# Two modulated transformer blocks with mixed attention and product-key expert layers

A Trainium2 kernel in Tile, and a series of changes to it. Each change is traced through the code, then its result is given.

The kernel runs two blocks over 256 tokens of width 1024, each a mixing stage (attention plus a second branch) followed by `peer`, which scores keys, picks the top 16 and sums gated expert rows. `Stream` brings weights in as `raw` tiles of [128, 2048], splits each half of those whose kind is in `HALVES` into an F32R `hi` and `lo` with ScalarE and VectorE, and hands the pairs to TensorE, where three products per pair rebuild most of the fp32 precision. Modulation vectors are summed on VectorE while weights stream, eight `column` matmuls on a scratch PSUM tile turn each sum into columns, and `finish_mod` adds the bias to them. Products go into the two `mm` slots of `ps_mm`, or into the per-stage PSUM pools, and are read out by ScalarE or VectorE. Tile derives all semaphores from the tile accesses, and the code's own order decides which tile of a tag is written first.

## The inputs

The reference program's inputs, by name, type and shape:

~~~text
x: float32 [1, 256, 1024]
c: float32 [1, 1024]
w_mod: float32 [1, 1024, 6144]
b_mod: float32 [1, 6144]
norm1_g: float32 [1, 1024]
w_in: float32 [1, 1024, 5648]
b_f: float32 [1, 16]
w_pool: float32 [1, 4, 128, 256]
pool_scale: float32 [1, 1024]
w_out: float32 [1, 1024, 1024]
norm2_g: float32 [1, 1024]
peer_w_query: float32 [1, 1024, 2048]
peer_sub_keys: float32 [1, 8, 2, 128, 128]
peer_u: float32 [1, 16384, 1024]
peer_v: float32 [1, 16384, 1024]
final_g: float32 [1024]
c_2: float32 [1, 1024]
w_ada_2: float32 [1, 1024, 6144]
b_ada_2: float32 [1, 6144]
g_mix_2: float32 [1, 1024]
w_in_2: float32 [1, 1024, 5888]
w_sb_o_2: float32 [1, 512, 1024]
w_dil_o_2: float32 [1, 256, 1024]
w_out_2: float32 [1, 1024, 1024]
g_ffn_2: float32 [1, 1024]
w_pq_2: float32 [1, 1024, 2048]
peer_keys_2: float32 [1, 8, 2, 128, 128]
peer_u_2: float32 [1, 16384, 1024]
peer_v_2: float32 [1, 16384, 1024]
g_final_2: float32 [1024]
~~~

## The kernel

This version passes the check below. Parts that the changes do not touch are left out, as marked.

~~~python
from contextlib import ExitStack
import numpy as np
import concourse.bass as bass
import concourse.tile as tile
from concourse import mybir
from concourse._compat import with_exitstack
F32 = mybir.dt.float32
F32R = mybir.dt.float32r
F16 = mybir.dt.float16
U32 = mybir.dt.uint32
AF = mybir.ActivationFunctionType
OP = mybir.AluOpType
AX = mybir.AxisListType
S = 256
D = 1024
NK = D // 128
EPS = 1e-6
NEG = -1e30
LOWEST = -3.0e38
GSCALE = 2.0 ** 14
RAW_BUFS = 3
SPLIT_BUFS = 3
AHEAD = 24
SLOT_PAIRS = 32 + AHEAD
GT = 8
LIVE = 4
EARLY = 1.5
FIRST = 36
EXTRA = 2
WW = 2.5
WHOLE = (18,)
# ... lines 32 to 34 left out
LAG = 2
RATE1 = 2
RATE2 = 2
HOLD = {(0, 3), (0, 4), (1, 1), (1, 0), (1, 2), (1, 3), (1, 4)}
# ... lines 39 to 41 left out
COLS = ["c", "c_2", "norm1_g", "norm2_g", "pool_scale", "g_mix_2", "g_ffn_2"]
def _offsets(sizes):
    out, o = {}, 0
    for k, n in sizes.items():
        out[k] = (o, o + n)
        o += n
    return out, o
HALVES = {
# ... lines 50 to 55 left out
class Stream:
    def __init__(self, nc, raw_pool, split_pool):
# ... lines 58 to 64 left out
        self.ready, self.vecs = [], []
    def widen(self, pool, n, end):
        self.wide_pool, self.wide, self.start, self.end = pool, n, self.made, end
    def ahead(self, most=9):
        while len(self.ready) < min(most, SPLIT_BUFS - 1 + (self.wide if self.cur < self.end else 0)):
            self.process()
    def add(self, ap, kind):
        self.units.append((ap, kind))
    def load(self):
        while self.loaded < len(self.units):
# ... lines 75 to 80 left out
            else:
                raw = self.raw_pool.tile([128, 2048], F32, name="raw", tag="raw")
# ... lines 83 to 85 left out
    def finish(self, i):
        self.finished.add(i)
        self.raws.pop(i)
        while self.done in self.finished:
            self.done += 1
        self.load()
    def vec(self):
        if self.vecs:
            i, gen = self.vecs[0]
            if next(gen, None) is None:
                self.vecs.pop(0)
                self.finish(i)
    def process(self, later=False):
        while self.cur >= self.loaded:
            self.vec()
        kind = self.units[self.cur][1]
        raw = self.raws[self.cur]
        if callable(kind):
            self.vecs.append((self.cur, kind(raw)))
            self.cur += 1
            return
        if kind == "whole":
            self.ready.append((self.cur, raw))
            self.cur += 1
            return
        pattern, sizes = HALVES[kind]
        src = raw.rearrange(pattern, **sizes)[:, self.part]
        pool = self.other.get((self.cur, self.part), self.split_pool)
        if self.cur < self.end and (self.made - self.start) % (SPLIT_BUFS + self.wide) < self.wide:
            pool = self.wide_pool
        self.made += 1
        hi = pool.tile([128, 1024], F32R, name="hi", tag="hi")
        lo = pool.tile([128, 1024], F32R, name="lo", tag="lo")
        hi, lo = (t.rearrange("p (k e) -> p k e", k=sizes["k"]) for t in (hi, lo))
        self.nc.scalar.activation(hi, src, AF.Copy)
        def rest():
            self.nc.vector.tensor_sub(lo, src, hi.bitcast(F32))
            self.ready.append((hi, lo))
            self.part += 1
            if self.part == 2:
                self.part = 0
                self.cur += 1
                self.finish(self.cur - 1)
        return rest if later else rest()
    def fill(self, n):
        while len(self.ready) < n and self.cur < len(self.units):
            self.process()
        while self.cur < self.loaded and callable(self.units[self.cur][1]):
            self.process()
    def settle(self):
        while self.vecs:
            self.vec()
    def take(self):
        self.fill(1)
        return self.ready.pop(0)
    def half(self):
        cur = self.take()
        self.fill(SPLIT_BUFS - 1)
        self.vec()
        return cur
class Weave:
    def __init__(self, rate):
        self.rate, self.now, self.tasks = rate, 0, []
    def add(self, gen):
        self.tasks.append([self.now + 1, gen])
    def tick(self, rate=None):
        self.now += 1
        left = rate or self.rate
        for t in list(self.tasks):
            if left and t[0] <= self.now:
                left -= 1
                wait = next(t[1], 0)
                if wait:
                    t[0] = self.now + wait
                else:
                    self.tasks.remove(t)
    def drain(self):
        while self.tasks:
            self.tick(1)
# ... lines 165 to 193 left out
):
    nc = tc.nc
    V, A, PE, GP = nc.vector, nc.scalar, nc.tensor, nc.gpsimd
    PSUM = bass.MemoryType.PSUM
    keep = ctx.enter_context(tc.tile_pool(name="keep", bufs=1))
    raw_pool = ctx.enter_context(tc.tile_pool(name="raws", bufs=RAW_BUFS))
    split_pool = ctx.enter_context(tc.tile_pool(name="splits", bufs=SPLIT_BUFS))
    ps_mm = ctx.enter_context(tc.tile_pool(name="ps_mm", bufs=2, space=PSUM))
    ctx.enter_context(tc.manual_schedule())
    st = Stream(nc, raw_pool, split_pool)
    def gap(pool, name, nbytes):
        pool.tile([128, nbytes // 4], F32, name=name)
    xpool = [ctx.enter_context(ExitStack())]
    def open_x():
        xpool[0] = ExitStack()
        p = xpool[0].enter_context(tc.tile_pool(name="xp", bufs=1, side="right"))
        return p.tile([128, 2, D], F32, name="xs")
    hpool = ctx.enter_context(tc.tile_pool(name="hp", bufs=1, side="right"))
    hT = (hpool.tile([128, NK, S], F32R, name="hhi"), hpool.tile([128, NK, S], F32R, name="hlo"))
    gap(hpool, "hgap", 96)
    dram = ctx.enter_context(tc.tile_pool(name="spill", bufs=1, space=bass.MemoryType.DRAM))
    x_spill = [dram.tile([128, 2, D], F32, name=f"x_spill{b}") for b in range(2)]
    xs = open_x()
    ncol = 8 * len(COLS) + 96
    colt = keep.tile([128, ncol], F32, name="colt")
    nc.scalar.dma_start(colt, cols)
    col = {n: colt[:, 8 * i:8 * i + 8] for i, n in enumerate(COLS)}
    bias = [colt[:, 8 * len(COLS) + 48 * b:8 * len(COLS) + 48 * b + 48] for b in range(2)]
    bft = keep.tile([16, 1], F32, name="bft")
    nc.scalar.dma_start(bft, b_f)
    ident = keep.tile([128, 128], F32, name="ident")
    nc.scalar.dma_start(ident, cst1[:, 0:128])
    ones = keep.tile([128, 128], F32, name="ones")
    V.memset(ones, 1.0)
    epst = keep.tile([128, 1], F32, name="epst")
    V.memset(epst, EPS)
    iota = keep.tile([128, 128], F16, name="iota")
    GP.iota(iota, pattern=[[1, 128]], base=0, channel_multiplier=0,
            allow_small_or_imprecise_dtypes=True)
    silu_c = keep.tile([128, 8], F32, name="silu_c")
    A.activation(silu_c, col["c_2"], AF.Silu)
    A.preload_act_table_set("natural_log_exp_and_others")
    modc = [keep.tile([128, 6, 8], F32, name=f"modc{b}") for b in range(2)]
    mod_acc = {}
    pending = []
    users = {}
    def mm_scratch():
        return ps_mm.tile([128, 512], F32, name="mm", tag="mm")
    scratch = [mm_scratch]
    def macc_of(pool, tag):
        return lambda: pool.tile([128, D], F32, name=tag, tag=tag)
    places = {"keep": macc_of(keep, "macc")}
    def column(t, ps, blocks):
        for e in blocks:
            PE.matmul(ps[:, e:e + 1], lhsT=t[:, e * 128:(e + 1) * 128], rhs=ones[:, 0:1],
                      start=True, stop=True)
    def finish_mod(b, j, t, ps):
        if ps is None:
            ps = scratch[0]()
            column(t, ps, range(8))
        def rest():
            dst = modc[b][:, j, :]
            V.tensor_add(dst, ps[:, 0:8], bias[b][:, 8 * j:8 * j + 8])
            if j in (1, 4):
                g = col[("norm1_g", "norm2_g", "g_mix_2", "g_ffn_2")[2 * b + (j == 4)]]
                V.scalar_tensor_tensor(dst, dst, 1.0, g, op0=OP.add, op1=OP.mult)
        return rest
    def finish_next():
        age, bj, t, place, ps = pending.pop(0)
        del users[place]
        return finish_mod(*bj, t, ps)
    def mod_handler(b, j, kp):
        def run(raw):
            if kp == 0:
                free = [p for p in places if p not in users]
                if not free:
                    yield 1
                    yield 1
                    finish_next()()
                    free = [p for p in places if p not in users]
                users[free[0]] = (b, j)
                mod_acc[b, j] = (places[free[0]](), free[0])
            t, place = mod_acc[b, j]
            cv = (col["c"], silu_c)[b]
            w = raw.rearrange("p (k e) -> p k e", k=2)
            parts = 2 if b == 0 and j < 2 and kp == 3 else 1
            ps = scratch[0]() if parts == 2 else None
            for e in range(parts):
                c = slice(e * (D // parts), (e + 1) * (D // parts))
                for k in range(2):
                    sc = cv[:, 2 * kp + k:2 * kp + k + 1]
                    if kp == 0 and k == 0:
                        V.tensor_scalar(t[:, c], w[:, k, c], sc, None, op0=OP.mult)
                    else:
                        V.scalar_tensor_tensor(t[:, c], w[:, k, c], sc, t[:, c], op0=OP.mult, op1=OP.add)
                    if parts == 2 and k:
                        column(t, ps, range(4 * e, 4 * e + 4))
                    if (e, k) != (parts - 1, 1):
                        yield 1
            if kp == 3:
                pending.append([0, (b, j), t, place, ps])
        return run
    def flush(age=3):
        for p in pending:
            p[0] += 1
        while pending and pending[0][0] >= age and (age == 0 or pending[0][1] not in HOLD):
            finish_next()()
    def load_gate(g, b, i):
        for half in range(2):
            ps = scratch[0]()
            spread_rows(g[:, half * 512:(half + 1) * 512], modc[b][:, 2 + 3 * i, 4 * half:4 * half + 4], ps,
                        1.0 / GSCALE if i else 1.0)
            yield 1
# ... lines 307 to 312 left out
    def add_mod(n=1):
        for _ in range(n):
            if mods:
                st.add(*mods.pop(0))
    last_v, first_v, xnext = [], [], []
    def peer_units(u, v, spread):
# ... lines 319 to 321 left out
        nu, nv = 32 + AHEAD, 0
        while nu < 64:
            plan.append(("v", nv))
            plan.append(("u", nu))
# ... lines 326 to 363 left out
    for i in range(4):
        st.add(w_out_2[i], "k8")
    ends.append(len(st.units))
    for i in range(8):
        st.add(w_pq_2[i], "e8")
    spread2 = {i: 1 for i in range(34 + AHEAD, 96 - AHEAD, 3)}
    plan2 = peer_units(peer_u_2, peer_v_2, spread2)
    small = ctx.enter_context(tc.tile_pool(name="small", bufs=2))
    def mm_tile():
        return ps_mm.tile([128, 2, 256], F32, name="mm", tag="mm")
    def passes(hi, lo, ahi, alo):
        return ((hi, ahi), (lo, ahi), (hi, alo))
    kick = [False]
    def mm_et(src, hook=None, tick=None):
        ps = mm_tile()
        if kick[0]:
            kick[0] = False
            for _ in range(4):
                PE.matmul(ps[:, 0, 0:64], lhsT=iota, rhs=iota[:, 0:64], start=True, stop=True)
        for j in range(2):
            hi, lo = st.half()
            for n in range(3):
                for k in range(8):
                    w, h = (hi, src[1]) if n == 2 else ((hi, lo)[n], src[0])
                    PE.matmul(ps[:, j, :], lhsT=w[:, k, :], rhs=h[:, k, :], start=n == 0 and k == 0,
                              stop=n == 2 and k == 7)
                if hook is not None:
                    hook()
            if tick is not None:
                st.ahead()
                tick()
        return ps
    def mm_first(src):
        ps = mm_tile()
        ws = [st.take(), st.take()]
        st.fill(1)
        for j in range(2):
            for k in range(8):
                for i in range(2):
                    PE.matmul(ps[:, j, :], lhsT=ws[j][i][:, k, :], rhs=src[0][:, k, :],
                              start=j == k == i == 0, stop=False, skip_group_check=True)
        for j in range(2):
            for k in range(8):
                PE.matmul(ps[:, j, :], lhsT=ws[j][0][:, k, :], rhs=src[1][:, k, :], start=False, stop=k == 7,
                          skip_group_check=True)
        return ps
# ... lines 410 to 418 left out
    def mm_te(src, tick=None):
        ps = mm_tile()
        for p in range(2):
            hi, lo = st.half()
            for tt in range(2):
                i = 0
                for w, h in passes(hi, lo, src[0], src[1]):
                    for k in range(4):
                        PE.matmul(ps[:, tt, :], lhsT=h[:, 4 * p + k, tt * 128:(tt + 1) * 128], rhs=w[:, k, :],
                                  start=p == 0 and tt == 0 and i == 0, stop=p == 1 and i == 11,
                                  skip_group_check=True)
                        i += 1
            if tick is not None:
                st.ahead()
                tick()
        return ps
    def rsqrt_seed(parts, base):
        r = small.tile([128, 2], F32, name="rstd", tag="rstd")[:, 0:len(parts)]
        for i, p in enumerate(parts):
            A.activation(r[:, i:i + 1], p, AF.Ln, bias=base[:, i:i + 1])
        A.activation(r, r, AF.Exp, scale=-0.5)
        return r
    def rsqrt_polish(r, v):
        n = r.shape[1]
        t = small.tile([128, 2], F32, name="rt", tag="rt")[:, 0:n]
# ... lines 444 to 449 left out
    def rsqrt_start(parts, base, v):
        return rsqrt_polish(rsqrt_seed(parts, base), v)
    def spread_rows(dst, r, ps, scale=1.0):
        n = r.shape[1]
        for i in range(n):
            PE.transpose(ps[:, i * 128:(i + 1) * 128], r[:, i:i + 1].to_broadcast([128, 128]), ident)
        A.activation(dst, ps[:, 0:128 * n], AF.Copy, scale=scale)
    def modulate(b, which, xT, rb, ubuf, first=None, group=8, mid=None):
        sh, gs = modc[b][:, 3 * which, :], modc[b][:, 3 * which + 1, :]
        us, late = {}, []
        def low(kk):
            V.scalar_tensor_tensor(hT[1][:, kk, :], us[kk], sh[:, kk:kk + 1], hT[0][:, kk, :].bitcast(F32),
                                   op0=OP.add, op1=OP.subtract)
        for g in range(0, 8, group):
            for kk in range(g, g + group):
                if kk % 2 == 0:
                    u = ubuf(kk // 2)
                us[kk] = u[:, kk % 2, :]
                for ps, c in xT(kk):
                    V.scalar_tensor_tensor(us[kk][:, c], ps, gs[:, kk:kk + 1], rb[:, c], op0=OP.mult, op1=OP.mult)
            if first is not None:
                first()
            for kk in range(g, g + group):
                A.activation(hT[0][:, kk, :], us[kk], AF.Identity, bias=sh[:, kk:kk + 1])
                late.append(kk)
            if mid is not None:
                mid(g)
            while late and not (which and g + group < 8):
                low(late.pop(0))
    def split_small(src, hi, lo):
        A.activation(hi, src, AF.Copy)
        V.tensor_sub(lo, src, hi.bitcast(F32))
    def turn(xT, xs, i):
        for k in range(2):
            for tt in range(2):
                kk = 2 * i + k
                PE.transpose(xT[i][:, k, tt * 128:(tt + 1) * 128], xs[:, tt, kk * 128:(kk + 1) * 128], ident)
    def norm_rows(ms, rbt, mid=None):
        base = small.tile([128, 2], F32, name="base", tag="base")
        v = small.tile([128, 2], F32, name="vv", tag="vv")
        V.scalar_tensor_tensor(base, ms[:, 0], EPS, ms[:, 1], op0=OP.add, op1=OP.add)
        V.tensor_add(base, base, ms[:, 2])
        V.tensor_add(v, base, ms[:, 3])
        r = rsqrt_start([ms[:, 3, tt:tt + 1] for tt in range(2)], base, v)
        if mid is not None:
            mid()
        rb = small.tile([128, S], F32, name="rb", tag="rb", bufs=1)
        spread_rows(rb, r, rbt)
        return rb
    def out_proj(b, yT, xs, gt, pool, at, rbt, ubuf):
        ms = small.tile([128, 4, 2], F32, name="pms")
        xT = [at().rearrange("p (k t) -> p k t", k=2) for _ in range(4)]
        tail = []
        for i2 in range(2):
            acc = [mm_tile(), mm_tile()]
            for p in range(2):
                for q in range(2):
# ... lines 507 to 515 left out
                    st.ahead()
                    while tail and p == 0 and q:
                        turn(xT, xs, tail.pop(0))
                    lo_part = st.process(later=True) if i2 and p and not q else None
                    if p == 1:
                        i = 2 * i2 + q
                        c = slice(i * 256, (i + 1) * 256)
                        t = pool.tile([128, 2, 256], F32, name="xadd", tag="xadd", bufs=2)
# ... lines 524 to 528 left out
                        tail.append(i)
                        if lo_part is not None:
                            lo_part()
                        if i == 1:
                            st.settle()
                            A.preload_act_table_set("natural_log_exp_and_others")
        turn(xT, xs, tail[0])
        pending.sort(key=lambda q: q[1] != (b, 4))
        scale = finish_next()
        turn(xT, xs, tail[1])
        rb = norm_rows(ms, rbt, lambda: st.fill(2))
        scale()
        rest = [finish_next() for _ in range(len(pending))]
        modulate(b, 1, lambda kk: [(xT[kk // 2][:, kk % 2, :], slice(0, 256))], rb, ubuf,
                 first=lambda: [r() for r in rest] and rest.clear(), group=4)
    def peer(b, plan, keys_d, gelu, xs):
        with ExitStack() as px:
# ... lines 546 to 549 left out
            def slots(p):
                s = p % SLOT_PAIRS
                return ring[0][:, 2 * s:2 * s + 2, :] if s < 32 else ring[1][:, 2 * s - 64:2 * s - 62, :]
            def settle():
                if state["evac"] is not None:
                    state["evac"]()
                    state["evac"] = None
            def u_unit(hT, hook=None):
                p = state["u"]
                state["u"] += 1
                settle()
                ps = mm_et(hT, hook)
                flush()
                state["evac"] = lambda: A.activation(slots(p), ps, gelu)
            with ExitStack() as rx:
                psp = px.enter_context(tc.tile_pool(name=f"ps_peer{b}", bufs=2, space=PSUM))
                tk = rx.enter_context(tc.tile_pool(name=f"topk{b}", bufs=1))
                wq = rx.enter_context(ExitStack())
                wqp = wq.enter_context(tc.tile_pool(name=f"wq{b}", bufs=1))
                kT = wqp.tile([128, 8, 2, 128], F32, name="kT")
# ... lines 570 to 572 left out
                pp = right.enter_context(tc.tile_pool(name=f"peer{b}", bufs=1, side="right"))
                idx1T = pp.tile([128, S, 2], F16, name="idx1T")
                idx2T = pp.tile([128, S, 2], F16, name="idx2T")
                gT = pp.tile([128, S, 2, 2], F16, name="gT")
                scs = tk.tile([128, 2, 8, 2, 128], F32, name="scs")
                sv = tk.tile([128, 2, 8, 2, 16], F32, name="sv")
                si = tk.tile([128, 2, 8, 2, 16], U32, name="si")
                ts = tk.tile([128, 2, 8, 16], F32, name="ts")
                pi = tk.tile([128, 2, 8, 16], U32, name="pi")
# ... lines 582 to 593 left out
                def topk_task():
                    def lists(tt, h):
                        for p in range(2):
                            rep = tk.tile([128, 128], F32, name="rep", tag="rep", bufs=4)
                            yield from top16(scs[:, tt, h, p, :], rep, sv[:, tt, h, p, :], si[:, tt, h, p, :], 200)
                        cand = tk.tile([128, 16, 16], F32, name="cand", tag="cand", bufs=3)
# ... lines 600 to 602 left out
                        rep = tk.tile([128, 256], F32, name="rep2", tag="rep2", bufs=3)
                        yield from top16(cand.rearrange("p a b -> p (a b)"), rep, ts[:, tt, h, :],
                                         pi[:, tt, h, :], 340)
                    for tt in range(2):
                        waiting, live = list(range(8)), []
                        while waiting or live:
                            while len(live) < 2 and waiting and have[0] > waiting[0]:
                                live.append(lists(tt, waiting.pop(0)))
                            if not live:
                                yield None
# ... lines 613 to 618 left out
                        ex = tk.tile([128, 8, 16], F32, name="ex", tag="ex", bufs=2)
                        V.tensor_sub(ex, ts[:, tt], ts[:, tt, :, 0:1].to_broadcast([128, 8, 16]))
                        bcs, ivs, pus = [], [], []
                        for p in range(2):
                            pu = tk.tile([128, 128], U32, name="pu", tag="pu", bufs=2)
                            pf = tk.tile([128, 128, 2], F16, name="pf", tag="pf", bufs=2)
# ... lines 625 to 629 left out
                            iv = tk.tile([128, 8, 16], F16, name="iv", tag="iv", bufs=2)
# ... lines 631 to 638 left out
                        for p in range(2):
                            pf, iv = bcs[p]
                            eq = tk.tile([128, 128, 16], F16, name="eq", tag="eq", bufs=2)
                            V.tensor_tensor(eq.rearrange("p t (j x) -> p t j x", x=2),
                                            pf[:, :, None, :].to_broadcast([128, 128, 8, 2]),
                                            iota[:, 0:16].rearrange("p (j x) -> p j x", x=2)[:, None].to_broadcast(
                                                [128, 128, 8, 2]), op=OP.is_equal)
                            yield 1150
# ... lines 647 to 652 left out
                            ii = tk.tile([128, 128], F32, name="ii", tag="ii", bufs=2)
                            V.tensor_add(ii, eq[:, :, 0], eq[:, :, 1])
                            ivs.append(ii)
                        sm = tk.tile([128, 8], F32, name="sm", tag="sm", bufs=2)
# ... lines 657 to 660 left out
                        ps3 = psp.tile([128, 4, 128], F32, name="g", tag="g")
                        for i, src in enumerate([ivs[0], ivs[1], ex.rearrange("p a b -> p (a b)")]):
                            PE.transpose(ps3[:, i, :], src, ident)
                        kick[0] = True
# ... lines 665 to 673 left out
                def run_task(budget):
                    while budget > 0:
                        r = next(task, "end")
                        if r is None or r == "end":
                            return r == "end"
                        budget -= r
                    return False
                prev = None
                def score(h, qT):
                    ps = psp.tile([128, 2, 2, 128], F32, name="g", tag="g")
# ... lines 684 to 688 left out
                    kick[0] = True
                    have[0] += 1
                for h in range(8):
                    ps = mm_et(hT) if h else mm_first(hT)
                    flush()
                    if prev is not None:
                        score(*prev)
                    qT = wqp.tile([128, 2, S], F32, name="qT", tag="qT", bufs=2)
# ... lines 697 to 704 left out
                ring[0] = right.enter_context(tc.tile_pool(name=f"ringa{b}", bufs=1, side="right")).tile(
                    [128, 64, S], F32, name="ringa")
                for i in range(31):
                    next(units)
                    u_unit(hT)
                    run_task(2800)
                while not run_task(1e9):
                    pass
            with ExitStack() as gx:
                bx = right.enter_context(ExitStack())
                ring[1] = bx.enter_context(tc.tile_pool(name=f"ringb{b}", bufs=1, side="right")).tile(
                    [128, 2 * AHEAD, S], F32, name="ringb")
                ax = gx.enter_context(ExitStack())
                acc_pool = ax.enter_context(tc.tile_pool(name=f"ps_acc{b}", bufs=1, space=PSUM))
                wk = gx.enter_context(tc.tile_pool(name=f"wk{b}", bufs=2))
                acc = [[acc_pool.tile([128, 512], F32, name=f"acc{tt}{dh}") for dh in range(2)] for tt in range(2)]
                ox = gx.enter_context(ExitStack())
                oh = ox.enter_context(tc.tile_pool(name=f"oh{b}", bufs=2))
                def gate_stages(half):
                    base = 64 * half
                    hot, gps = {}, {}
                    def pairs(ap):
                        return ap.rearrange("p t (j x) -> p t j x", x=2)
                    def lanes(lo, n):
                        return iota[:, lo:lo + n].rearrange("p (j x) -> p j x", x=2)[:, None].to_broadcast(
                            [128, GT, n // 2, 2])
                    def each(ap, n):
                        return ap[:, :, None, :].to_broadcast([128, GT, n // 2, 2])
                    def hots(g):
                        c = slice(g * GT, (g + 1) * GT)
                        b1 = oh.tile([128, GT, 64], F16, name="b1", tag="b1", bufs=1)
                        V.tensor_tensor(pairs(b1), lanes(base, 64), each(idx1T[:, c], 64), op=OP.is_equal)
                        b2 = oh.tile([128, GT, 128], F16, name="b2", tag="b2")
                        V.tensor_tensor(pairs(b2), lanes(0, 128), each(idx2T[:, c], 128), op=OP.is_equal)
                        gg = oh.tile([128, GT, 2, 64], F16, name="gg", tag="gg")
# ... lines 740 to 742 left out
                    def mms(g):
                        b2, gg = hot.pop(g)
                        ps = psp.tile([128, GT, 64], F32, name="g", tag="g")
# ... lines 746 to 767 left out
                def w_split(p):
                    if p >= 64 or p in wready or p in WHOLE:
                        return
                    hi = wk.tile([128, 2, S], F32R, name="whi", tag="whi")
                    lo = wk.tile([128, 2, S], F32R, name="wlo", tag="wlo")
# ... lines 773 to 816 left out
                    def hook(per):
                        state["h"] += 1
                        while state["g"] < min(total, int(state["h"] * total / (per * span))):
                            next(gen, None)
                            state["g"] += 1
# ... lines 822 to 840 left out
                for i in range(30):
                    if i == AHEAD:
                        bx.close()
                        fp = gx.enter_context(tc.tile_pool(name=f"fin{b}", bufs=1))
                        xf = fp.tile([128, 2, D], F32, name="xf")
                        nc.gpsimd.dma_start(xf, x_spill[b])
                        gt = fp.tile([128, D], F32, name="gate")
                        late = load_gate(gt, b, 1)
                        fg = fp.tile([128, D], F32, name="fg")
                        if b:
                            y = fp.tile([128, 2, D], F32, name="y")
# ... lines 852 to 854 left out
                        hold = gx.enter_context(tc.tile_pool(name=f"hold{b}", bufs=3))
# ... lines 856 to 878 left out
                ms = small.tile([128, 2, 2, 2], F32, name="fms")
                sc = small.tile([128, 2, 4], F32, name="fsc")
                scr = fp.tile([128, 512], F32, name="scr")
                xT = {}
                def last_mms(tt, dh):
                    for p, j, (whi, wlo), (vhi, vlo) in held:
                        for n, (w, v) in enumerate(((whi, vhi), (whi, vlo), (wlo, vhi))):
                            PE.matmul(acc[tt][dh], lhsT=w[:, j, tt * 128:(tt + 1) * 128],
                                      rhs=v[:, dh * 512:(dh + 1) * 512], start=False,
                                      stop=p == 63 and j == 1 and n == 2)
                def add_x(tt, dh):
                    c = slice(dh * 512, (dh + 1) * 512)
                    t = fp.tile([128, 512], F32, name="fx", tag="fx", bufs=2)
# ... lines 892 to 898 left out
                def turn_x(tt, dh):
                    xT[tt, dh] = acc_pool.tile([128, 512], F32, name="xT", tag=f"acc{tt}{dh}")
                    for k in range(4):
                        kk = 4 * dh + k
                        PE.transpose(xT[tt, dh][:, k * 128:(k + 1) * 128], xf[:, tt, kk * 128:(kk + 1) * 128], ident)
                order = ((0, 0), (0, 1), (1, 0), (1, 1))
                for tt, dh in order:
# ... lines 906 to 916 left out
                    def scaled(tt, dh):
                        c = slice(dh * 512, (dh + 1) * 512)
                        V.tensor_mul(y[:, tt, c], xf[:, tt, c], fg[:, c])
# ... lines 920 to 926 left out
                    if dh:
                        V.tensor_scalar(base, m[:, 0:1], EPS, None, op0=OP.add)
                        seed = rsqrt_seed([m[:, 1:2]], base)
                    if not tt:
                        scaled(tt, dh)
                    if dh:
# ... lines 933 to 943 left out
                if b == 0:
# ... lines 945 to 951 left out
                    rest = [finish_next()]
                    scale()
                    turn_x(1, 1)
                    r = rsqrt_start([part[:, 0:1], part[:, 1:2]], base, v)
# ... lines 956 to 958 left out
                    rb = small.tile([128, S], F32, name="rb", tag="rb", bufs=1)
                    spread_rows(rb, r, psp.tile([128, 512], F32, name="g", tag="g"))
                    rest += [finish_next() for _ in range(len(pending))]
                    turns = [0, 1]
                    def shift_ready():
                        while rest:
                            rest.pop(0)()
                        if not r1:
                            V.tensor_add(v, v1, ms[:, :, 0, 1])
                    def next_x(g):
                        tt = turns.pop(0)
                        if tt == 0:
                            r1.append(rsqrt_start([ms[:, i, 0, 1:2] for i in range(2)], v1, v))
                        A.activation(xnext[0][:, tt, :], xf[:, tt, :], AF.Copy, scale=r1[0][:, tt:tt + 1])
                    r1 = []
                    modulate(1, 0, lambda kk: [(xT[tt, kk // 4][:, (kk % 4) * 128:(kk % 4 + 1) * 128],
                                                slice(tt * 128, (tt + 1) * 128)) for tt in range(2)], rb,
                             lambda kp: fp.tile([128, 512], F32, name="fx", tag="fx", bufs=2).rearrange(
                                 "p (k t) -> p k t", k=2), first=shift_ready, group=4, mid=next_x)
                else:
                    right.close()
    with ExitStack() as mx:
        pa = mx.enter_context(tc.tile_pool(name="mix1", bufs=1))
        ps = mx.enter_context(tc.tile_pool(name="ps_mix1", bufs=6, space=PSUM))
        off, n1 = _offsets(CST1)
        ct = pa.tile([128, n1 - 128], F32, name="cst1")
        cs = {k: ct[:, a - 128:b - 128] for k, (a, b) in off.items() if a >= 128}
        wf = pa.tile([128, 8, 16], F32, name="wf")
        wp = pa.tile([128, 4, 256], F32, name="wp")
        places["pa"] = macc_of(pa, "macc1")
        def at():
            return ps.tile([128, 512], F32, name="at", tag="at")
        scratch[0] = at
        sga = pa.tile([128, 8, S], F32, name="sga")
        def ubuf(kp):
            return sga[:, 2 * kp:2 * kp + 2, :]
        qT = pa.tile([128, 8, S], F32, name="qT")
        kT = pa.tile([128, 8, S], F32, name="kT")
        vv = pa.tile([128, 2, D], F32, name="vv")
        oT = pa.tile([128, 8, S], F32, name="oT")
# ... lines 999 to 1001 left out
        ms = small.tile([128, 2], F32, name="ms1")
        v = small.tile([128, 2], F32, name="vv", tag="vv")
        base = small.tile([128, 2], F32, name="base", tag="base")
# ... lines 1005 to 1013 left out
        for tt in range(2):
            A.activation(vv[:, tt, :], xs[:, tt, :], AF.Copy, scale=r[:, tt:tt + 1])
        xT = [at().rearrange("p (k t) -> p k t", k=2) for _ in range(4)]
        for i in range(4):
            turn(xT, vv, i)
        for _ in range(4):
            st.process()
            st.settle()
        flush(0)
        sh, gs = modc[0][:, 0, :], modc[0][:, 1, :]
# ... lines 1024 to 1028 left out
        st.fill(1)
# ... lines 1030 to 1043 left out
        wfh = pa.tile([128, 8, 16], F32R, name="wfh")
        wfl = pa.tile([128, 8, 16], F32R, name="wfl")
        gap(pa, "ygap0", 64)
        yh = pa.tile([128, 8, S], F32R, name="yh")
        yl = pa.tile([128, 8, S], F32R, name="yl")
        gap(pa, "ygap1", 64)
        up = pa.tile([128, 4, 16 + S], F32, name="up")
        V.memset(up[:, :, 0:16], 0.0)
        pl = pa.tile([128, 4, S], F32, name="pl")
        lf = pa.tile([128, 2, 16], F32, name="lf")
        f8 = pa.tile([128, 2, 16], F32, name="f8")
        def forget():
            split_small(wf, wfh, wfl)
            yield 1
            p = at()
            i = 0
            for w, h in passes(wfh, wfl, hT[0], hT[1]):
# ... lines 1061 to 1063 left out
            fT = pa.tile([16, S], F32, name="fT")
            A.activation(fT, p[0:16, 0:256], AF.Identity, bias=bft)
            yield 1
            p = at()
            for tt in range(2):
                PE.transpose(p[:, tt * 16:(tt + 1) * 16], fT[:, tt * 128:(tt + 1) * 128], ident[0:16, 0:16])
            f = pa.tile([128, 32], F32, name="fl")
            V.tensor_copy(f, p[:, 0:32])
            e = pa.tile([128, 32], F32, name="fe")
# ... lines 1073 to 1083 left out
        def attn(hp):
            fm = pa.tile([128, 2, 384], F32, name="fm", tag="fm", bufs=1)
# ... lines 1086 to 1099 left out
            pm = pa.tile([128, 2, 384], F32, name="pm", tag="pm", bufs=LIVE)
            m = small.tile([128, 4], F32, name="am", tag="am", bufs=LIVE)
            l = small.tile([128, 4], F32, name="al", tag="al", bufs=LIVE)
# ... lines 1103 to 1127 left out
            pt = pa.tile([128, 2, 384], F32, name="pt", tag="pt", bufs=3)
            for j in range(2):
                p = at()
                PE.transpose(p[:, 0:128], pm[:, j, 256:384], ident)
                PE.transpose(p[:, 128:256], pm[:, j, 0:128], ident)
                PE.transpose(p[:, 256:384], pm[:, j, 128:256], ident)
                if j:
                    A.activation(pt[:, j, :], p[:, 0:384], AF.Copy)
                else:
                    V.tensor_copy(pt[:, j, :], p[:, 0:384])
            yield Y4
            p = at()
            for j in range(2):
                h = 2 * hp + j
                o = p[64 * j:64 * j + 64]
                PE.matmul(o[:, 0:256], lhsT=vv[:, 0, h * 64:(h + 1) * 64], rhs=pt[:, j, 0:256],
                          start=True, stop=False)
                PE.matmul(o[:, 128:256], lhsT=vv[:, 1, h * 64:(h + 1) * 64], rhs=pt[:, j, 256:384],
                          start=False, stop=True)
            A.activation(oT[:, hp, :], p[:, 0:256], AF.Copy)
        def attn_all():
            live = []
            waiting = list(range(8))
            while live or waiting:
                if len(live) < LIVE and waiting and waiting[0] // 2 < have[0]:
                    live.append([0, attn(waiting.pop(0))])
                done = 0
                for t in list(live):
                    t[0] -= 1
                    if t[0] <= 0 and done < RATE1:
                        done += 1
                        t[0] = next(t[1], 0)
                        if not t[0]:
                            live.remove(t)
                yield 1
        def pool_means():
            prev, width = up, 1
            for g in range(4):
                t = pa.tile([128, 4 * (16 + S)], F32, name="win", tag="win", bufs=2).rearrange(
# ... lines 1167 to 1188 left out
        if WIDE1:
            st.widen(mx.enter_context(tc.tile_pool(name="wide1", bufs=WIDE1)), WIDE1, ends[0])
        weave = Weave(4)
        weave.add(forget())
        for n in names1:
# ... lines 1194 to 1212 left out
            else:
                sg = pa.tile([128, 2, S], F32, name="sgb", tag="xadd", bufs=2)
# ... lines 1215 to 1218 left out
                if i == 0:
                    gate = pa.tile([128, 4 * (16 + S)], F32, name="gate", tag="win", bufs=2)[:, 0:D]
                    weave.add(load_gate(gate, 0, 0))
        assert not weave.tasks
        out_proj(0, (yh, yl), xs, gate, pa, at, at()[:, 0:256], ubuf)
        scratch[0] = mm_scratch
    places = {"keep": places["keep"]}
    peer(0, plan1, keys, AF.Gelu, xs)
    with ExitStack() as mx:
        xs = xnext[0]
        pa = mx.enter_context(tc.tile_pool(name="mix2", bufs=1))
        ps = mx.enter_context(tc.tile_pool(name="ps_mix2", bufs=4, space=PSUM))
        psz = mx.enter_context(tc.tile_pool(name="ps_z2", bufs=1, space=PSUM))
        off, n2 = _offsets(CST2)
        ct = pa.tile([128, n2 - 128], F32, name="cst2")
        nc.gpsimd.dma_start(ct, cst2[:, 128:n2])
        cs = {k: ct[:, a - 128:b - 128] for k, (a, b) in off.items() if a >= 128}
        nones = pa.tile([128, 128], F32, name="nones")
        GP.memset(nones, -1.0)
        sqT = pa.tile([128, 4, S], F32, name="sqT")
        skT = pa.tile([128, 4, S], F32, name="skT")
        svv = pa.tile([128, 2, 512], F32, name="svv")
        dqT = pa.tile([128, 6, S], F32, name="dqT")
        dkT = pa.tile([128, 6, S], F32, name="dkT")
        dvv = pa.tile([128, 3, 2, 256], F32, name="dvv")
        sga = pa.tile([128, 8, S], F32, name="sga")
        sgb = pa.tile([128, 8, S], F32, name="sgb")
        gap(pa, "ogap0", 64)
        osh = pa.tile([128, 4, S], F32R, name="osh")
        osl = pa.tile([128, 4, S], F32R, name="osl")
        odh = pa.tile([128, 2, S], F32R, name="odh")
        odl = pa.tile([128, 2, S], F32R, name="odl")
        gap(pa, "ogap1", 64)
        def at():
            return ps.tile([128, 512], F32, name="at", tag="at")
        def sb(hp):
            z = pa.tile([128, 2, 384], F32, name="z", tag="wa", bufs=3)
            for j in range(2):
                r = slice(64 * j, 64 * j + 64)
                p = at()
                PE.matmul(p[:, 0:256], lhsT=skT[r, hp, 0:128], rhs=sqT[r, hp, :], start=True, stop=True)
                PE.matmul(p[:, 256:384], lhsT=skT[r, hp, 128:256], rhs=sqT[r, hp, 128:256],
                          start=True, stop=True)
                V.scalar_tensor_tensor(z[:, j, :], p[:, 0:384], 0.125, cs["sbmask"], op0=OP.mult, op1=OP.add)
            l = pa.tile([128, 2, 384], F32, name="l", tag="wb", bufs=4)
            A.activation(l, z, AF.Abs)
            A.activation(l, l, AF.Exp, scale=-1.0)
            A.activation(l, l, AF.Ln, bias=1.0)
            yield 2
            V.scalar_tensor_tensor(l, z, 0.0, l, op0=OP.max, op1=OP.add)
            yield LAG
            for j in range(2):
                p = at()
                PE.matmul(p[:, 0:256], lhsT=cs["after"], rhs=l[:, j, 0:256], start=True, stop=False)
                PE.matmul(p[:, 128:256], lhsT=nones, rhs=l[:, j, 256:384], start=False, stop=True)
                PE.matmul(p[:, 256:384], lhsT=cs["after"], rhs=l[:, j, 256:384], start=True, stop=True)
                V.tensor_add(z[:, j, :], z[:, j, :], p[:, 0:384])
            A.activation(z, z, AF.Exp)
            yield 2
            p = at()
            for j in range(2):
                h = 2 * hp + j
                o = p[64 * j:64 * j + 64]
                PE.matmul(o[:, 0:256], lhsT=svv[:, 0, h * 64:(h + 1) * 64], rhs=z[:, j, 0:256],
                          start=True, stop=False)
                PE.matmul(o[:, 128:256], lhsT=svv[:, 1, h * 64:(h + 1) * 64], rhs=z[:, j, 256:384],
                          start=False, stop=True)
            A.activation(osh[:, hp, :], p[:, 0:256], AF.Copy)
            V.tensor_sub(osl[:, hp, :], p[:, 0:256], osh[:, hp, :].bitcast(F32))
        def rope(dst, g, raw):
# ... lines 1289 to 1293 left out
            t = pa.tile([128, 2, S], F32, name="rp", tag="xadd", bufs=2)
# ... lines 1295 to 1298 left out
        DT_ = {}
        def dil(h):
            j, r = h // 2, slice(64 * (h % 2), 64 * (h % 2) + 64)
            pm = pa.tile([128, 3, 384], F32, name="dp", tag="wa", bufs=3)
            m = small.tile([128, 2], F32, name="dm", tag="dm", bufs=LIVE)
            l = small.tile([128, 2], F32, name="dl", tag="dl", bufs=LIVE)
            z1 = psz.tile([128, 4, 256], F32, name="z1", tag="z1")
# ... lines 1306 to 1325 left out
            pt = pa.tile([128, 3, 384], F32, name="dpt", tag="wb", bufs=4)
# ... lines 1327 to 1353 left out
        def heads():
            live = []
            waiting = [("s", i) for i in range(4)] + [("d", i) for i in range(4)]
            while live or waiting:
                if len(live) < 3 and waiting and (
                        waiting[0][1] // 2 < have[0] if waiting[0][0] == "s" else have[1] and ropes[0] == 6):
                    k, i = waiting.pop(0)
                    live.append([0, (sb if k == "s" else dil)(i)])
                done = 0
# ... lines 1363 to 1370 left out
        if WIDE2:
            st.widen(mx.enter_context(tc.tile_pool(name="wide2", bufs=WIDE2)), WIDE2, ends[1])
# ... lines 1373 to 1378 left out
        for n in names2:
# ... lines 1380 to 1390 left out
            elif kind in ("dq", "dk"):
                raw = pa.tile([128, 2, S], F32, name="rraw", tag="rraw", bufs=2)
# ... lines 1393 to 1397 left out
            else:
                dst = sga if kind == "ga" else sgb
                A.activation(dst[:, c, :], pm_, AF.Sigmoid if soft else AF.Copy)
                if not soft:
                    raws.append(dst[:, c, :])
                    if not weave.tasks:
                        soft = True
                        gate = pa.tile([128, D], F32, name="gate")
# ... lines 1406 to 1421 left out
        out_proj(1, (yh, yl), xs, gate, pa, at, psz.tile([128, 4, 256], F32, name="z1", tag="z1")[:, 0, :],
                 lambda kp: sga[:, 2 * kp:2 * kp + 2, :])
    peer(1, plan2, keys_2, AF.Gelu_apprx_tanh, xs)
_INS = ["x", "cols", "b_f", "cst1", "cst2", "w_mod", "w_in", "w_f", "w_pool", "w_out", "w_query",
        "keys", "peer_u", "peer_v", "final_g", "w_ada_2", "w_in_2", "w_br", "w_out_2", "w_pq_2",
        "keys_2", "peer_u_2", "peer_v_2", "g_final_2"]
_OUTS = [((256, 1024), "float32")]
def _constants():
# ... lines 1430 to 1449 left out
    cos = np.tile(np.cos(ang), (4, 1))
    sin = np.tile(np.sin(ang), (4, 1))
# ... lines 1452 to 1463 left out
    def units(w):
        k, n = w.shape
        kt = k // 128
        e = 2048 // kt
        return w.reshape(kt, 128, n // e, e).transpose(2, 1, 0, 3).reshape(n // e, 128, 2048)
    def mod(w):
        return w.reshape(4, 2, 128, 6, 1024).transpose(3, 0, 2, 1, 4).reshape(24, 128, 2048)
# ... lines 1471 to 1497 left out
def kernel(**inputs):
# ... lines 1499 to 1506 left out
    for name in _INS:
        a = _np.ascontiguousarray(laid[name])
        arrays[f"in_{name}_dram"] = a
        args.append(nc.dram_tensor(f"in_{name}_dram", a.shape, _mybir.dt.from_np(a.dtype), kind="ExternalInput").ap())
    for i, (shape, dtype) in enumerate(_OUTS):
        dt = _mybir.dt.from_np(_np.dtype(dtype))
        args.append(nc.dram_tensor(f"out_{i}_dram", shape, dt, kind="ExternalOutput").ap())
# ... lines 1514 to 1519 left out
~~~

## The check

Each version is built for the chip and then run in the instruction-level simulator with its race detector on. The run must end, and the outputs must be finite and agree with the reference within bounds. A version can fail by a data race (a PSUM bank conflict among them), a semaphore race, a deadlock, NaN or inf, wrong values, a read of memory that it has not written, or a refusal by the build. The simulator fills memory that was never written with NaN and refuses most reads of bytes that still belong to an earlier tile. Tile gives a tile its slot at its first write; tiles of one tag take their slots in the order in which the code first writes them, while other ready work may be reordered; a deadlock over slots is found when the kernel is built.

## Change 1, to the kernel above

~~~diff
--- before.py
+++ after.py
@@ -373,13 +373,8 @@
         return ps_mm.tile([128, 2, 256], F32, name="mm", tag="mm")
     def passes(hi, lo, ahi, alo):
         return ((hi, ahi), (lo, ahi), (hi, alo))
-    kick = [False]
     def mm_et(src, hook=None, tick=None):
         ps = mm_tile()
-        if kick[0]:
-            kick[0] = False
-            for _ in range(4):
-                PE.matmul(ps[:, 0, 0:64], lhsT=iota, rhs=iota[:, 0:64], start=True, stop=True)
         for j in range(2):
             hi, lo = st.half()
             for n in range(3):
@@ -661,7 +656,6 @@
                         ps3 = psp.tile([128, 4, 128], F32, name="g", tag="g")
                         for i, src in enumerate([ivs[0], ivs[1], ex.rearrange("p a b -> p (a b)")]):
                             PE.transpose(ps3[:, i, :], src, ident)
-                        kick[0] = True
                         c = slice(tt * 128, (tt + 1) * 128)
                         two = [ps3[:, i, :, None].to_broadcast([128, 128, 2]) for i in range(3)]
                         A.activation(idx1T[:, c], two[0], AF.Copy)
@@ -686,7 +680,6 @@
                             PE.matmul(ps[:, tt, p, :], lhsT=qT[:, p, tt * 128:(tt + 1) * 128],
                                       rhs=kT[:, h, p, :], start=True, stop=True)
                     A.activation(scs[:, :, h], ps, AF.Copy)
-                    kick[0] = True
                     have[0] += 1
                 for h in range(8):
                     ps = mm_et(hT) if h else mm_first(hT)
@@ -1043,10 +1036,8 @@
         nc.sync.dma_start(wp, w_pool)
         wfh = pa.tile([128, 8, 16], F32R, name="wfh")
         wfl = pa.tile([128, 8, 16], F32R, name="wfl")
-        gap(pa, "ygap0", 64)
         yh = pa.tile([128, 8, S], F32R, name="yh")
         yl = pa.tile([128, 8, S], F32R, name="yl")
-        gap(pa, "ygap1", 64)
         up = pa.tile([128, 4, 16 + S], F32, name="up")
         V.memset(up[:, :, 0:16], 0.0)
         pl = pa.tile([128, 4, S], F32, name="pl")
@@ -1243,12 +1234,10 @@
         dvv = pa.tile([128, 3, 2, 256], F32, name="dvv")
         sga = pa.tile([128, 8, S], F32, name="sga")
         sgb = pa.tile([128, 8, S], F32, name="sgb")
-        gap(pa, "ogap0", 64)
         osh = pa.tile([128, 4, S], F32R, name="osh")
         osl = pa.tile([128, 4, S], F32R, name="osl")
         odh = pa.tile([128, 2, S], F32R, name="odh")
         odl = pa.tile([128, 2, S], F32R, name="odl")
-        gap(pa, "ogap1", 64)
         def at():
             return ps.tile([128, 512], F32, name="at", tag="at")
         def sb(hp):
~~~

The change removes the `kick` flag with the four matmuls on `iota` that it triggered in `mm_et`, and drops the `gap` tiles around `yh`, `yl`, `osh`, `osl`, `odh` and `odl`. Two things are to be checked: whether each `mm_et` tile, now first written after `st.half()`, still gets its `ps_mm` slot in order, and whether the F32R tiles keep valid, separate addresses without the gaps.

`mm_et` takes `ps = mm_tile()` and now writes it only after `hi, lo = st.half()`. `half` can run a mod handler into `finish_next()()`, whose scratch tile of tag `mm` is written by the 8 matmuls of `column` and read by `V.tensor_add(dst, ps[:, 0:8], ...)` in that same call. `u_unit` calls `settle()` before `mm_et`, which emits the gelu read of the preceding tile, and the query loop carries `qT` in SBUF to `score(*prev)`, not `ps`. The scratch tile and then `ps` therefore pass through the 2 slots without waiting on later code. `start=n == 0 and k == 0` opens each half, so no value rested on the `iota` matmuls.

`yh` and `yl` take 8 × 256 × 4 = 8,192 bytes per partition, `osh` and `osl` 4,096, `odh` and `odl` 2,048, each under its own name. A dropped gap was 64 bytes, and `gap` returns no handle, so nothing accessed it. Since 64 is a multiple of 4, later starts keep the fp32 alignment that the Trainium skill's SBUF page requires.

Verdict: it passes the check.

Result: the version passed the check.

## Change 2, to the kernel above

~~~diff
--- before.py
+++ after.py
@@ -1137,13 +1137,11 @@
                     V.tensor_copy(pt[:, j, :], p[:, 0:384])
             yield Y4
             p = at()
-            for j in range(2):
-                h = 2 * hp + j
-                o = p[64 * j:64 * j + 64]
-                PE.matmul(o[:, 0:256], lhsT=vv[:, 0, h * 64:(h + 1) * 64], rhs=pt[:, j, 0:256],
-                          start=True, stop=False)
-                PE.matmul(o[:, 128:256], lhsT=vv[:, 1, h * 64:(h + 1) * 64], rhs=pt[:, j, 256:384],
-                          start=False, stop=True)
+            for i in range(2):
+                for j in range(2):
+                    h = 2 * hp + j
+                    PE.matmul(p[64 * j:64 * j + 64, 128 * i:256], lhsT=vv[:, i, h * 64:(h + 1) * 64],
+                              rhs=pt[:, j, 256 * i:256 + 128 * i], start=i == 0, stop=i == 1)
             A.activation(oT[:, hp, :], p[:, 0:256], AF.Copy)
         def attn_all():
             live = []
~~~

The change reorders the four value matmuls of `attn` so that both heads' `start=True` matmuls into `p` come before both `stop=True` matmuls. Two things are to be checked: whether the start on partitions 64 to 127 leaves the open group and written-bits of partitions 0 to 63 intact, and whether the new slices of `p`, `vv` and `pt` address the same operands as before.

`p = at()` is [128, 512] F32, which is 2,048 bytes per partition: one whole bank. For `i = 0` the two matmuls write `p[0:64, 0:256]` and `p[64:128, 0:256]` with `start=True`. The Trainium skill's PSUM page states that a start clears written-bits over the bank times the 32-partition quadrants written, and that groups in different quadrants are independent. Head `j = 0` covers quadrants 0 and 1, head `j = 1` covers 2 and 3, so the second start leaves the first group's bits set. The two `i = 1` matmuls then add on columns 128 to 255, while columns 0 to 127 keep their single product.

The slice `128 * i:256` gives columns 0:256 and 128:256. `256 * i:256 + 128 * i` gives `pt` columns 0:256 and 256:384, and `vv[:, i, ...]` gives the two token halves; these are the four operand sets of the old lines, with the same `start` and `stop` values. No `yield` stands among the matmuls, and both copies into `pt` precede `yield Y4`. `A.activation(oT[:, hp, :], p[:, 0:256], AF.Copy)` follows all four, so it reads complete sums.

Verdict: it passes the check.

Result: the version passed the check.

## Change 3, to the kernel above

~~~diff
--- before.py
+++ after.py
@@ -201,8 +201,6 @@
     ps_mm = ctx.enter_context(tc.tile_pool(name="ps_mm", bufs=2, space=PSUM))
     ctx.enter_context(tc.manual_schedule())
     st = Stream(nc, raw_pool, split_pool)
-    def gap(pool, name, nbytes):
-        pool.tile([128, nbytes // 4], F32, name=name)
     xpool = [ctx.enter_context(ExitStack())]
     def open_x():
         xpool[0] = ExitStack()
@@ -210,7 +208,6 @@
         return p.tile([128, 2, D], F32, name="xs")
     hpool = ctx.enter_context(tc.tile_pool(name="hp", bufs=1, side="right"))
     hT = (hpool.tile([128, NK, S], F32R, name="hhi"), hpool.tile([128, NK, S], F32R, name="hlo"))
-    gap(hpool, "hgap", 96)
     dram = ctx.enter_context(tc.tile_pool(name="spill", bufs=1, space=bass.MemoryType.DRAM))
     x_spill = [dram.tile([128, 2, D], F32, name=f"x_spill{b}") for b in range(2)]
     xs = open_x()
@@ -686,7 +683,6 @@
                             PE.matmul(ps[:, tt, p, :], lhsT=qT[:, p, tt * 128:(tt + 1) * 128],
                                       rhs=kT[:, h, p, :], start=True, stop=True)
                     A.activation(scs[:, :, h], ps, AF.Copy)
-                    kick[0] = True
                     have[0] += 1
                 for h in range(8):
                     ps = mm_et(hT) if h else mm_first(hT)
@@ -1043,10 +1039,8 @@
         nc.sync.dma_start(wp, w_pool)
         wfh = pa.tile([128, 8, 16], F32R, name="wfh")
         wfl = pa.tile([128, 8, 16], F32R, name="wfl")
-        gap(pa, "ygap0", 64)
         yh = pa.tile([128, 8, S], F32R, name="yh")
         yl = pa.tile([128, 8, S], F32R, name="yl")
-        gap(pa, "ygap1", 64)
         up = pa.tile([128, 4, 16 + S], F32, name="up")
         V.memset(up[:, :, 0:16], 0.0)
         pl = pa.tile([128, 4, S], F32, name="pl")
@@ -1243,12 +1237,10 @@
         dvv = pa.tile([128, 3, 2, 256], F32, name="dvv")
         sga = pa.tile([128, 8, S], F32, name="sga")
         sgb = pa.tile([128, 8, S], F32, name="sgb")
-        gap(pa, "ogap0", 64)
         osh = pa.tile([128, 4, S], F32R, name="osh")
         osl = pa.tile([128, 4, S], F32R, name="osl")
         odh = pa.tile([128, 2, S], F32R, name="odh")
         odl = pa.tile([128, 2, S], F32R, name="odl")
-        gap(pa, "ogap1", 64)
         def at():
             return ps.tile([128, 512], F32, name="at", tag="at")
         def sb(hp):
~~~

The change removes `gap` and its tiles beside `hT`, `yh`, `yl` and the `osh` to `odl` group, and stops `score` from setting `kick[0]`, which `topk_task` still sets. Two things are to be checked: whether the `mm_et` tile after `score` gets its slot and starts its accumulation correctly without the extra matmuls, and whether the F32R tiles keep valid, separate addresses without the gaps.

`score` writes its products into a `psp` tile of tag `g` and reads it with `A.activation(scs[:, :, h], ps, AF.Copy)`, so it takes no `mm` slot. Unless `topk_task` has set the flag, the next `mm_et` skips the branch and first writes `ps` after `st.half()`. A sum finished in there by `finish_next()()` writes one `mm` scratch tile and emits its `V.tensor_add` at once. `settle()` in `u_unit` emits the preceding tile's read before `mm_et`, and the query loop keeps `qT`, not `ps`, across trips. Two slots therefore suffice. Each half `j` opens with `start=n == 0 and k == 0` and runs 3 × 8 = 24 matmuls. The start for `j = 1` clears bits of the bank, not the finished data of `j = 0`, so the `iota` matmuls supplied nothing.

`hhi`, `hlo`, `yh` and `yl` take 8,192 bytes per partition, `osh` and `osl` 4,096, `odh` and `odl` 2,048, all under separate names. The gaps were 96 or 64 bytes without a handle, so they held no data. Both sizes are multiples of 4, so the tiles behind them move to starts that still suit 4-byte elements.

Verdict: it passes the check.

Result: the version passed the check.
